# A change to a kernel

A Trainium2 kernel in Tile. Each change is traced through the code before it is run; then its result is given, and at the end why.

## The inputs

From the reference program:

~~~python
D_MODEL = 2048
BATCH = 1
SEQ = 512
DEPTH = 1
CHUNK = 64
MEM_TOKENS = 256
NORM_EPS = 1e-6
GDN_HEAD_DIM = 128
GDN_WIDTH = D_MODEL // 2
GDN_HEADS = GDN_WIDTH // GDN_HEAD_DIM
GDN_CONV = 4
GDN_COLS = 4 * GDN_WIDTH + 2 * GDN_HEADS
RWKV_HEAD_DIM = 64
RWKV_WIDTH = D_MODEL - GDN_WIDTH
RWKV_HEADS = RWKV_WIDTH // RWKV_HEAD_DIM
RWKV_DECAY_RANK = 64
RWKV_AAA_RANK = 64
RWKV_GATE_RANK = 160
RWKV_GN_EPS = 64e-5
RWKV_COLS = 3 * RWKV_WIDTH + RWKV_DECAY_RANK + RWKV_AAA_RANK + RWKV_GATE_RANK
IN_PROJ_COLS = GDN_COLS + RWKV_COLS
XA_HEADS = 4
XA_HEAD_DIM = D_MODEL // XA_HEADS
D_FF = 4 * D_MODEL
kernel_name = "hybrid_gdn_rwkv7_xattn_block"
~~~

The reference program's inputs, by name, type and shape:

~~~text
x: float32 [1, 512, 2048]
mem: float32 [1, 256, 2048]
norm_mix: float32 [1, 2048]
w_in: float32 [1, 2048, 7472]
gdn_conv_w: float32 [1, 4, 3072]
gdn_A_log: float32 [1, 8]
gdn_dt_bias: float32 [1, 8]
gdn_norm_w: float32 [1, 128]
rwkv_mu: float32 [1, 3360]
rwkv_w0: float32 [1, 1024]
rwkv_w2: float32 [1, 64, 1024]
rwkv_a0: float32 [1, 1024]
rwkv_a2: float32 [1, 64, 1024]
rwkv_g2: float32 [1, 160, 1024]
rwkv_k_k: float32 [1, 1024]
rwkv_k_a: float32 [1, 1024]
rwkv_r_k: float32 [1, 16, 64]
rwkv_ln_w: float32 [1, 1024]
rwkv_ln_b: float32 [1, 1024]
w_out: float32 [1, 2048, 2048]
norm_xattn: float32 [1, 2048]
norm_mem: float32 [1, 2048]
xattn_wq: float32 [1, 2048, 2048]
xattn_wk: float32 [1, 2048, 2048]
xattn_wv: float32 [1, 2048, 2048]
xattn_wo: float32 [1, 2048, 2048]
norm_mlp: float32 [1, 2048]
mlp_w_up: float32 [1, 2048, 8192]
mlp_w_down: float32 [1, 8192, 2048]
norm_final: float32 [2048]
~~~

## The kernel

This version passes the check below. Parts that the changes do not touch are left out, as marked.

~~~python
import math
from contextlib import ExitStack
import numpy as np
import concourse.bass as bass
import concourse.tile as tile
from concourse import mybir
F32 = mybir.dt.float32
F32R = mybir.dt.float32r
AF = mybir.ActivationFunctionType
ALU = mybir.AluOpType
AX = mybir.AxisListType
PSUM = bass.MemoryType.PSUM
DRAM = bass.MemoryType.DRAM
P = 128
T = 512
# ... lines 16 to 22 left out
for _n, _w in (("ident", 128), ("ones", 128), ("mA", 128),
               ("lv64", 2 * 64), ("cen", 64), ("sneg", 128), ("mbias", 128),
# ... lines 25 to 37 left out
def constants():
# ... lines 39 to 54 left out
    put("cen", np.tile(np.eye(64) - 1.0 / 64, (2, 1)))
# ... lines 56 to 59 left out
def build(tc, I, out):
    nc = tc.nc
    V, S, GP, PE = nc.vector, nc.scalar, nc.gpsimd, nc.tensor
# ... lines 63 to 66 left out
    pw = es.enter_context(tc.tile_pool(name="pw", bufs=1))
    pa = es.enter_context(tc.tile_pool(name="pa", bufs=1))
# ... lines 69 to 93 left out
    def psb(nm, tag="mx", bufs=2):
        return tile_of(ps, [P, 512], F32, tag, nm, bufs)
    def mm(o, l, r, start=True, stop=True):
        PE.matmul(o, l, r, start=start, stop=stop)
# ... lines 98 to 100 left out
    def split(src, hi, lo, gain=None):
        if gain is None:
            S.copy(hi, src)
# ... lines 104 to 110 left out
    def wraw():
        wcnt[0] += 1
        return tile_of(pw, [P, 1024], F32, "wraw", f"wraw{wcnt[0]}", NWR)
    def wsplit():
        scnt[0] += 1
        return (tile_of(pw, [P, 1024], F32R, "whi", f"whi_{scnt[0]}", NWS),
                tile_of(pw, [P, 1024], F32R, "wlo", f"wlo_{scnt[0]}", NWS))
# ... lines 118 to 123 left out
    def gemm(pt, wsrc, nk, hi, lo):
        for h in range(nk // 8):
            wh, wl = wload(wsrc[:, h * 1024:(h + 1) * 1024] if nk > 8 else wsrc)
            for kk in range(8):
                k = h * 8 + kk
                sl = slice(kk * P, (kk + 1) * P)
                mm(pt, wh[:, sl], hi[k], start=(k == 0), stop=False)
                mm(pt, wh[:, sl], lo[k], start=False, stop=False)
                mm(pt, wl[:, sl], hi[k], start=False, stop=(k == nk - 1))
    clock = dict.fromkeys(("PE", "DVE", "ACT", "POOL", "SP"), 0.0)
    landed, seen, slot, holder, turns = {}, {}, {}, {}, {}
    state = {"table": "", "dma": 0.0, "shape": None}
    CROSS = 150.0
    def tile_of(pool, shape, dt, tag, nm, bufs):
        t = pool.tile(shape, dt, tag=tag, name=nm, bufs=bufs)
        turns[tag] = turns.get(tag, -1) + 1
        slot[t.tensor.name] = (tag, turns[tag] % bufs)
        holder[tag, turns[tag] % bufs] = t.tensor.name
        return t
    def where(a):
        n = a.tensor.name
        k = slot.get(n, n)
        assert holder.get(k, n) == n, (n, holder[k])
        return k
    class Lane:
        def __init__(self, eng, key, wait=0.0, margin=0.0):
            self.eng, self.key, self.slack = eng, key, (wait, margin)
        def __getattr__(self, nm):
            def op(*a, **k):
                aps = [x for x in list(a) + [k[n] for n in sorted(k) if n != "out"] if isinstance(x, bass.AP)]
                out = k["out"] if "out" in k else aps.pop(0)
                return self.key, nm, getattr(self.eng, nm), a, k, out, aps, self.slack
            return op
    SL, SM = Lane(nc.sync, "SP", wait=6000.0), Lane(nc.sync, "SP", margin=2500.0)
    DV, AC, GS, TE, SY = (Lane(e, k) for e, k in ((V, "DVE"), (S, "ACT"), (GP, "POOL"), (PE, "PE"), (nc.sync, "SP")))
    def cost(op):
        eng, nm, _, a, k, out, ins, _ = op
        n = out.free_size()
        if eng == "PE":
            l = ins[0]
            if l.dtype == F32R:
                return n * 0.417 + (13.3 if state["shape"] is None else 120.0)
            sh = (l.partition_size(), l.free_size())
            sw = 0 if state["shape"] == sh or sh == (128, 128) else 100
            if nm == "transpose":
                return sw + (110 if sh[0] > 64 else 40)
            if sh == (64, 64):
                return sw + (32 if op[5].tensor.name[:2] in ("ri", "gi", "pa", "pv", "pu", "pw", "pk") else 59)
            return sw + (115 if sh[0] < 128 and n == 128 else 2 * max(n * 0.84, 114))
        if eng == "DVE":
            if nm == "memset":
                return 60 + 0.3 * n
            if nm == "tensor_scalar":
                return 210 + 0.45 * n
            if nm == "tensor_tensor_scan":
                return 90 + 2.2 * n
            return 190 + 1.05 * n if nm == "scalar_tensor_tensor" else 154 + 1.05 * n
        if eng == "ACT":
            need = {AF.Tanh: "e", AF.Ln: "l", AF.Exp: "e"}.get(a[2] if len(a) > 2 else None)
            return (140 + 0.885 * n + 80 * sum(isinstance(x, bass.AP) for x in k.values())
                    + (40 if len(a) > 2 else 0) + (1283 if need and need != state["table"] else 0))
        if eng == "POOL":
            return 116 + 0.75 * n if nm == "memset" else 235 + 2.3 * n
        return 100.0
    def start(op):
        eng, out = op[0], where(op[5])
        t = clock[eng]
        for b, log in [(where(i), landed) for i in op[6]] + [(out, landed), (out, seen)]:
            x, by = log.get(b, (0.0, eng))
            if eng == "SP" and by == "DMA" and b == out and log is landed:
                continue
            t = max(t, x + op[7][0] + (0.0 if by == eng else CROSS))
        return t
    def issue(op):
        eng, nm, f, a, k, out, ins, slack = op
        t = start(op)
        d = cost(op)
        f(*a, **k)
        if eng == "SP":
            clock[eng] = t + (620 if any(x.tensor.name[:2] in ("bg", "nd") for x in [out] + ins) else 330)
            size = math.prod(out.shape) * 4
            state["dma"] = max(state["dma"], t + 330) + size / 300
            t, eng = max(state["dma"] + 700, t + 2900) + slack[1], "DMA"
        else:
            t += d
            clock[eng] = t
        if eng == "PE":
            state["shape"] = None if ins[0].dtype == F32R else (ins[0].partition_size(), ins[0].free_size())
        if eng == "ACT" and len(a) > 2 and a[2] in (AF.Tanh, AF.Ln, AF.Exp):
            state["table"] = "l" if a[2] == AF.Ln else "e"
        landed[where(out)] = (t, eng)
        for i in ins:
            b = where(i)
            if seen.get(b, (0.0, 0))[0] < t:
                seen[b] = (t, eng)
    events = set()
    chains = []
    def chain(gen, rank, done=None):
        chains.append([gen, rank, done, None, None])
    def after(*ev):
        return lambda: ev in events
    def run():
        while chains:
            best = None
            for c in list(chains):
                while c[3] is None:
                    if c[4] is not None:
                        if not c[4]():
                            break
                        c[4] = None
                    try:
                        r = next(c[0])
                    except StopIteration:
                        chains.remove(c)
                        if c[2] is not None:
                            events.add(c[2])
                        break
                    if callable(r):
                        c[4] = r
                    else:
                        c[3] = r
                if c[3] is None:
                    continue
                t = start(c[3])
                key = (t + (0 if c[3][0] == "PE" else 150 * c[1]), c[1])
                if best is None or key < best[0]:
                    best = (key, c)
            if best is None:
                assert not chains or any(c[4] is None or c[4]() for c in chains), "stuck"
                continue
            c = best[1]
            issue(c[3])
            c[3] = None
    def rsq_(o, x, scale, eps, bias=None):
        yield AC.activation(o, x, AF.Ln, bias=eps, scale=scale)
        if bias is None:
            yield AC.activation(o, o, AF.Exp, scale=-0.5)
        else:
            yield AC.activation(o, o, AF.Exp, scale=-0.5, bias=bias)
    def split_(src, hi, lo, gain=None):
        if gain is None:
            yield AC.copy(hi, src)
            yield DV.tensor_tensor(out=lo, in0=src, in1=hi.bitcast(F32), op=ALU.subtract)
        else:
            yield AC.activation(hi, src, AF.Copy, scale=gain)
            yield DV.scalar_tensor_tensor(out=lo, in0=src, scalar=gain, in1=hi.bitcast(F32),
                                          op0=ALU.mult, op1=ALU.subtract)
    lock = []
    def sums_(pt, which, sq):
        yield lambda: not lock
        lock.append(pt)
        hi, lo = (tile_of(pm, [P, 512], F32R, t, f"{t}_{pt.tensor.name}", 1) for t in ("sumh", "suml"))
        yield from split_(sq, hi, lo)
        yield TE.matmul(pt, which, lo, start=True, stop=False)
        yield TE.matmul(pt, which, hi, start=False, stop=True)
        lock.pop()
    def act_tile(nm, dt=F32R):
        return tile_of(pa, [P, 512], dt, "act", nm, 32)
    mixd = [pd.tile([P, T], F32, name=f"mixd{i}", tag=f"mixd{i}") for i in range(16)]
    KQd = [pd.tile([P, 1024], F32, name=f"kqd{i}", tag=f"kqd{i}") for i in range(16)]
    VOd = [pd.tile([P, 8, 512], F32, name=f"vod{i}", tag=f"vod{i}") for i in range(4)]
    rstd = pc.tile([P, T], F32, name="rstd")
    pm_cm = tc.tile_pool(name="pm", bufs=1)
    pm = pm_cm.__enter__()
    cnt = [0]
    def tl(tag, w=512, bufs=1, shape=None):
        cnt[0] += 1
        return tile_of(pm, shape or [P, w], F32, tag, f"{tag}_{cnt[0]}", bufs)
    NSH = {"sr": 2, "st": 1, "sg": 2}
    def short(w=512, t="sr"):
        return tl(t, 512, NSH[t])[:, 0:w]
    manual = tc.manual_schedule()
    manual.__enter__()
    mem4 = [I["memT"][:, k4 * 4:k4 * 4 + 4, :] for k4 in range(4)]
    NSQ = (50, 51, 52, 53)
    wq = [("w", I["w_in"][n][:, h * 1024:(h + 1) * 1024]) for h in range(2) for n in range(2)]
    for n in range(2, NIN):
# ... lines 301 to 317 left out
    def loader():
        w = nm = 0
        for i, (kind, _) in enumerate(wq):
            yield lambda: i in raws
            if kind == "w":
                if w in (2, 3):
                    hi, lo = (tile_of(pm, [P, 1024], F32R, t, f"w{t}", 1) for t in ("BK", "AR", "GA", "GB")[2 * w - 4:2 * w - 2])
# ... lines 325 to 329 left out
                if w in piece:
                    yield after("piece", w)
# ... lines 332 to 344 left out
    def consts():
# ... lines 346 to 348 left out
        events.add(("consts",))
# ... lines 350 to 352 left out
    def pieces():
        for i in piece:
            halves[i] = hi, lo = wsplit()
            yield from split_(piece[i], hi[:, 0:512], lo[:, 0:512])
            events.add(("piece", i))
    def half(i):
        return lambda: i in halves and (i not in piece or ("piece", i) in events)
# ... lines 360 to 374 left out
    def xsum():
# ... lines 376 to 384 left out
        yield after("consts")
        pt = psb("pss", "scr", 1)
        yield TE.matmul(pt, ones, acc, start=True, stop=True)
# ... lines 388 to 393 left out
    def derived():
        yield DV.tensor_scalar(out=omu, in0=cols("mu"), scalar1=-1.0, scalar2=1.0, op0=ALU.mult, op1=ALU.add)
        for t in (hw0, ha0, hka, hgnw, hconv):
            yield DV.tensor_scalar(out=t, in0=t, scalar1=0.5, scalar2=None, op0=ALU.mult)
        yield after("consts")
        yield DV.tensor_copy(onesr, ones)
        yield DV.memset(bonesr.bitcast(F32), 0.0)
        for h in (slice(0, 64), slice(64, 128)):
            yield DV.tensor_copy(bonesr[h, h], ones[h, h])
    ybuf = [pm.tile([P, 515], F32, name=f"y{i}") for i in range(NY)]
    yfree = list(range(NY))
    ys = {}
    def evict(n, pt):
        yield after("rstd")
        yield lambda: bool(yfree)
        b = yfree.pop(0)
        yield DV.tensor_tensor(out=ybuf[b][:, 3:515], in0=pt, in1=rstd, op=ALU.mult)
        ys[n] = b
        events.add(("py", n))
    def gemm_(pts, his, los, first, nk=KD, left=None):
        w = len(pts)
        for h in range(nk // 8):
            for j in range(w):
                yield half(first + h * w + j)
            for kk in range(8):
                k = h * 8 + kk
                sl = slice(kk * P, (kk + 1) * P)
# ... lines 421 to 423 left out
                for j, pt in enumerate(pts):
                    wh, wl = halves[first + h * w + j]
                    yield TE.matmul(pt, wh[:, sl], his[k], start=(k == 0), stop=False)
                    yield TE.matmul(pt, wh[:, sl], los[k], start=False, stop=False)
                    yield TE.matmul(pt, wl[:, sl], his[k], start=False, stop=(k == nk - 1))
                if left:
                    events.add((left, k))
# ... lines 431 to 433 left out
    def projections():
# ... lines 435 to 438 left out
        for n in range(2, NIN):
            if n == NSQ[3] + 3:
                yield after("macc")
                pt = psb("pms", "mm", 2)
                mc = ybuf[macc[0]]
                yield TE.matmul(pt[:, 0:M], ones, mc[:, 0:M], start=True, stop=False)
                yield TE.matmul(pt[:, 0:M], ones, mc[:, M:2 * M], start=False, stop=True)
                chain(memnorm(pt, mc[:, M:2 * M]), 1)
            if n >= 4:
                yield after("py", n - 2)
# ... lines 449 to 451 left out
        yield after("py", NIN - 2)
        kpt = {}
        for i, (n, h) in enumerate(kpo):
            if h == 0:
                yield after("kp", n - 2) if n >= 2 else after("py", NIN - 1)
# ... lines 457 to 460 left out
            for k in range(8 * h, 8 * h + 8):
                yield lambda: len(mhl) > k
                sl = slice(k % 8 * P, k % 8 * P + P)
                ab = [TE.matmul(pt, wh[:, sl], mhl[k], start=k == 0, stop=k == KD - 1),
                      TE.matmul(pt[:, 0:M], wl[:, sl], mhl[k][:, 0:M], start=False, stop=False)]
# ... lines 466 to 472 left out
        for i in range(2 * KD):
            n, g = i // 2, i % 2
            yield after("kp", KD - 2 + i) if i < 2 else after("kq", i - 2)
# ... lines 476 to 478 left out
            for hh, pt in enumerate(pts):
                for d in range(4):
                    k = g * 8 + hh * 4 + d
                    sl = slice((hh * 4 + d) * P, (hh * 4 + d + 1) * P)
                    ab = [TE.matmul(pt, wh[:, sl], khl[k], start=d == 0, stop=d == 3),
                          TE.matmul(pt[:, 0:M], wl[:, sl], khl[k][:, 0:M], start=False, stop=False)]
# ... lines 485 to 487 left out
    def kevict(n, pt, hi, lo):
        if n == 0:
            yield after("mrs")
        else:
            yield after("kp", n - 1)
        u, t, mw = rstd[:, M:2 * M], ybuf[macc[0]][:, 0:M], ybuf[macc[0]][:, M:2 * M]
        yield AC.copy(u, pt[:, M:2 * M])
        yield DV.tensor_tensor(out=t, in0=pt[:, 0:M], in1=u, op=ALU.add)
        yield DV.tensor_tensor(out=t, in0=t, in1=mw, op=ALU.mult)
        yield from split_(t, hi, lo)
        events.add(("kp", n))
        if n == KD - 1:
            yield after("mrs", 1)
            yfree.append(macc[0])
    def qevict(i, pts):
        yield lambda: bool(yfree)
        b = yfree.pop(0)
        for hh, pt in enumerate(pts):
            o = ybuf[b][:, hh * M:(hh + 1) * M]
            yield AC.copy(o, pt[:, 0:M])
            yield DV.tensor_tensor(out=o, in0=o, in1=pt[:, M:2 * M], op=ALU.add)
        events.add(("kq", i))
        yield SY.dma_start(KQd[i // 2][:, i % 2 * 512:i % 2 * 512 + 512], ybuf[b][:, 0:512])
        yfree.append(b)
    def shiftmix(n, mi, o):
        yield after("py", n)
        y = ybuf[ys[n]]
        yield AC.activation(o, y[:, 2:514], AF.Copy, scale=col("mu", mi))
        yield DV.scalar_tensor_tensor(out=o, in0=y[:, 3:515], scalar=omu[:, mi:mi + 1],
                                      in1=o, op0=ALU.mult, op1=ALU.add)
        yfree.append(ys.pop(n))
    wa = pq.tile([P, T], F32, name="wa")
# ... lines 520 to 522 left out
    def rows():
# ... lines 524 to 526 left out
        g8 = slice(32, 40)
        b8 = slice(64, 72)
        yield after("rstd")
        yield AC.activation(nA, col("alog"), AF.Exp)
        yield DV.tensor_scalar(out=nA, in0=nA, scalar1=-1.0, scalar2=None, op0=ALU.mult)
# ... lines 532 to 534 left out
        yield after("derived")
        yield from shiftmix(0, 0, wa)
        yield AC.activation(wa[0:64, :], wa[0:64, :], AF.Tanh)
        sg1, y2 = tl("gAq"), tl("gkt")
        yield from shiftmix(1, 1, sg1)
        yield AC.activation(sg1, sg1, AF.Tanh, scale=0.5)
        yield DV.tensor_scalar(out=sg1, in0=sg1, scalar1=0.5, scalar2=0.5, op0=ALU.mult, op1=ALU.add)
        yield from split_(sg1, sgh, sgl)
        events.add(("lowrank",))
# ... lines 544 to 546 left out
        yield DV.tensor_scalar(out=y2[0:32, :], in0=y2[0:32, :], scalar1=0.5, scalar2=0.5,
                               op0=ALU.mult, op1=ALU.add)
        yield AC.copy(sst[0:32, :], y2[0:32, :])
        yield AC.copy(sst[64:96, :], y2[0:32, :])
        yield DV.tensor_tensor(out=y2[0:32, :], in0=y2[0:32, :], in1=sst[0:32, :].bitcast(F32), op=ALU.subtract)
        yield AC.copy(sst[32:64, :], y2[0:32, :])
        x_, e_ = short(t="st"), tl("gkn")
        yield DV.tensor_scalar(out=x_[g8, :], in0=y2[g8, :], scalar1=col("dtb")[g8, :], scalar2=None, op0=ALU.add)
        yield DV.scalar_tensor_tensor(out=e_[g8, :], in0=x_[g8, :], scalar=-1.0, in1=x_[g8, :],
                                      op0=ALU.mult, op1=ALU.min)
        yield AC.activation(e_[g8, :], e_[g8, :], AF.Exp)
        yield AC.activation(e_[g8, :], e_[g8, :], AF.Ln, bias=b_one[g8, :])
        yield DV.scalar_tensor_tensor(out=x_[g8, :], in0=x_[g8, :], scalar=0.0, in1=e_[g8, :],
                                      op0=ALU.max, op1=ALU.add)
        yield DV.tensor_scalar(out=x_[g8, :], in0=x_[g8, :], scalar1=nA[g8, :], scalar2=None, op0=ALU.mult)
        yield DV.tensor_tensor_scan(out=R[g8, :], data0=rs128[g8, :], data1=x_[g8, :], initial=0.0,
                                    op0=ALU.mult, op1=ALU.add)
# ... lines 564 to 566 left out
        yield DV.tensor_tensor(out=t3[g8], in0=R3[g8, :, P - 1:P].broadcast_to([8, 4, P]),
                               in1=R3[g8], op=ALU.subtract)
        yield AC.activation(R[96:104, :], tail[g8, :], AF.Exp)
        yield DV.tensor_scalar(out=R[b8, :], in0=R[b8, :], scalar1=0.5, scalar2=0.5, op0=ALU.mult, op1=ALU.add)
        pt = psb("prt", "scg", 1)
        for c in range(4):
            yield TE.transpose(pt[:, c * P:(c + 1) * P], R[:, c * P:(c + 1) * P], ident)
        yield SY.dma_start(Rd, R[32:96, :])
        yield DV.tensor_copy(RT, pt.rearrange("p (c a b) -> p c a b", a=4, b=32)[:, :, 1:4, 0:8])
    hA, hB = HALF = slice(0, 64), slice(64, 128)
    solving = []
    TAU = [0] * 4 + [1] * 4
    def pairs(*lists):
        for i in range(0, max(map(len, lists)), 2):
            for l in lists:
                yield from l[i:i + 2]
# ... lines 583 to 604 left out
    def inverse_blocks(nm, store, m, tags, temps, ready, out, moved=False):
# ... lines 606 to 628 left out
        for t, b in (("T", Td), ("U", Ud)):
            yield SY.dma_start(views(bg[m, t])[1], b)
        for t, dst in (("T", Tm), ("U", Tt)):
            full = views(bg[m, t])[0]
            n = m // 2
            for z in (0, 1):
                if t == "T" or not moved:
                    yield SM.dma_start(dst[HALF[z]], full[:, z * n:z * n + n, :])
                else:
                    for c in (0, n // 2):
                        yield SM.dma_start(dst[HALF[z ^ (c > 0)], c:c + n // 2, :],
                                           full[:, z * n + c:z * n + c + n // 2, :])
        out += [Tm, Tt]
    def inverse_levels(nm, Tm, Tt, N3, tags, big):
# ... lines 643 to 645 left out
        def prod(a, b, out, l, r):
            return TE.matmul(out[HALF[b]], l[HALF[a]], r[HALF[a]], start=True, stop=True)
        for l in range(2):
            mk = K("lv64")[:, l * 64:(l + 1) * 64].unsqueeze(1).broadcast_to([P, 2, 64])
            xt = tl(tags[0])
            X = v(xt)
            px = [psb(f"{nm}x{l}", "mg"), psb(f"{nm}w{l}", "mg")]
            pr = lambda c, r: prod(r, r ^ c // 2, col64(px[c // 2], c % 2), N3[:, c, r * 64:r * 64 + 64], Tm[:, c, :])
            yield from pairs([pr(*x) for x in L], [pr(*x) for x in H])
            for f in (0, 1):
                yield DV.tensor_tensor(out=X[:, f * 2:f * 2 + 2], in0=v(px[f])[:, 0:2], in1=mk, op=ALU.mult)
            A, B = psb(f"{nm}u{l}", "mg"), psb(f"{nm}t{l}", "mg")
            tx = lambda c, a, b, o, n: prod(a, b, col64(o, n), Tt[:, c, :], X[:, c, :])
            xt_ = lambda c, a, b, o, n: prod(a, b, col64(o, n), X[:, c, :], Tt[:, c, :])
            if l == 0:
                yield from pairs([tx(c, r, r, A, 4 + c) for c, r in L] + [xt_(c, r, r, A, c) for c, r in L + H],
                                 [tx(c, 1 - r, r, B, c - 2) for c, r in H])
                yield DV.tensor_tensor(out=Tm[:, 0:2], in0=Tm[:, 0:2], in1=v(A[:, 256:512])[:, 0:2], op=ALU.add)
                yield DV.tensor_tensor(out=Tm[:, 2:4], in0=Tm[:, 2:4], in1=v(B)[:, 0:2], op=ALU.add)
                yield DV.tensor_tensor(out=Tt, in0=Tt, in1=v(A), op=ALU.add)
                for a, b, x in ((hA, hB, 64), (hB, hA, 0)):
                    yield AC.copy(big[b, 2:4, x:x + 64], Tt[a, 2:4])
        yield from pairs([p for c in (0, 1) for p in (tx(c, 0, 0, A, c), xt_(c, 1, 1, A, c))],
                         [p for c in (2, 3) for p in (tx(c, 1, 0, B, c - 2), xt_(c, 0, 1, B, c - 2))])
        for f, pt in ((0, A), (2, B)):
            yield DV.tensor_tensor(out=Tm[hA, f:f + 2], in0=Tm[hA, f:f + 2], in1=v(pt)[hA, 0:2], op=ALU.add)
        for f, pt, x in ((0, A, Tt[hB, 0:2]), (2, B, big[hB, 2:4, 64:128])):
            yield DV.tensor_tensor(out=big[hB, f:f + 2, 64:128], in0=x, in1=v(pt)[hB, 0:2], op=ALU.add)
        ys_ = [prod(0, 1, col64(B, 4 + c), N3[:, c, 64:128], Tm[:, c, :]) for c in range(4)]
        us = [xt_(c, c // 2, 0, (A, B)[c // 2], 2 + c % 2) for c in (0, 2, 1, 3)]
        for p in zip(us, ys_):
            yield from p
        Y = xt[:, 256:512]
        yield DV.tensor_copy(Y[hB], B[hB, 256:512])
        for f, pt, x in ((0, A, Tt[hA, 0:2]), (2, B, big[hA, 2:4, 0:64])):
            yield DV.tensor_tensor(out=big[hA, f:f + 2, 0:64], in0=x, in1=v(pt)[hA, 2:4], op=ALU.add)
        for c in range(4):
            yield TE.matmul(col64(A, 4 + c)[hA], Y[hB, c * 64:(c + 1) * 64], big[hB, c, 64:128], start=True, stop=True)
        yield DV.tensor_copy(big[hA, :, 64:128], v(A[:, 256:512])[hA])
    def rwkv(j):
        base = 3 + 7 * j
        js = slice(j * P, (j + 1) * P)
        lw = tl("lw", P)
        yield SM.dma_start(lw, I["w2a2"][:, js])
        c3 = lambda a: a.rearrange("p (c t) -> p c t", t=64)
        yield after("lowrank")
        yield after("zeros")
        pW, pA = psb(f"pW{j}"), psb(f"pA{j}")
        yield TE.matmul(pW, lw[0:64, :], wa[0:64, :], start=True, stop=True)
        yield TE.matmul(pA, lw[64:128, :], wa[64:128, :], start=True, stop=True)
        tw = short()
        yield AC.activation(tw, pW, AF.Tanh, scale=0.5, bias=hw0[:, j:j + 1])
        tA = tl("tA")
        yield AC.activation(tA, pA, AF.Tanh, scale=0.5, bias=ha0[:, j:j + 1])
        yield DV.tensor_scalar(out=tw, in0=tw, scalar1=-0.5 * C, scalar2=-0.5 * C, op0=ALU.mult, op1=ALU.add)
        Lg = short()
        yield DV.tensor_tensor_scan(out=Lg, data0=K("rst64"), data1=tw, initial=0.0, op0=ALU.mult, op1=ALU.add)
        E1 = tl("E1", shape=[P, 8, 65])
        yield DV.memset(E1[:, :, 0:1], 1.0)
        yield AC.activation(E1[:, :, 1:65], c3(Lg), AF.Exp)
        E2 = tl("E2")
        yield AC.activation(E2, Lg, AF.Exp, scale=-1.0)
        k_ = tl("k")
        yield from shiftmix(base + 1, 4 + 3 * j, k_)
        sq = short()
        yield AC.activation(sq, k_, AF.Square, scale=col("kk", j))
        pn = psb(f"pn{j}")
        yield from sums_(pn, bonesr, sq)
        kp = tl("kp")
        yield DV.tensor_scalar(out=kp, in0=tA, scalar1=-1.0, scalar2=hka[:, j:j + 1], op0=ALU.add, op1=ALU.mult)
        yield DV.scalar_tensor_tensor(out=kp, in0=kp, scalar=1.0, in1=k_, op0=ALU.add, op1=ALU.mult)
        yield from rsq_(sq, pn, 1.0, b_eps6)
        kk = short()
        yield DV.scalar_tensor_tensor(out=kk, in0=k_, scalar=col("kk", j), in1=sq, op0=ALU.mult, op1=ALU.mult)
        r_ = tl("r")
        yield from shiftmix(base, 3 + 3 * j, r_)
        v_ = tl("v")
        yield from shiftmix(base + 2, 5 + 3 * j, v_)
        if j:
            yield after("po", j - 1)
        lam = tl("lam", 8, 2)
        yield DV.tensor_copy(lam.unsqueeze(2), E1[:, :, 64:65])
        BK = tl("BK", shape=[P, 8, 2, 64])
        kE = short()
        yield DV.scalar_tensor_tensor(out=kE, in0=kk, scalar=0.5, in1=E2, op0=ALU.mult, op1=ALU.mult)
        AR = tl("AR", shape=[P, 8, 2, 64])
        yield DV.scalar_tensor_tensor(out=AR[:, :, 0, :], in0=c3(kk), scalar=-1.0, in1=E1[:, :, 0:64],
                                      op0=ALU.mult, op1=ALU.mult)
        yield DV.tensor_tensor(out=AR[:, :, 1, :], in0=c3(r_), in1=E1[:, :, 1:65], op=ALU.mult)
        for h, a, b in ((hA, 0, 1), (hB, 1, 0)):
            yield DV.scalar_tensor_tensor(out=BK[h, :, a, :], in0=c3(tA)[h], scalar=1.0, in1=c3(kE)[h],
                                          op0=ALU.add, op1=ALU.mult)
            yield DV.tensor_tensor(out=BK[h, :, b, :], in0=c3(kp)[h], in1=c3(E2)[h], op=ALU.mult)
        flat = lambda a: a.rearrange("p a b -> p (a b)")
        G = [tl(f"G{nm}", shape=[P, 8, P]) for nm in "AB"]
        GA, GB = G
        for q in range(2):
            pgs = [psb(f"pg{nm}{j}_{q}") for nm in "AB"]
            for c in range(4):
                for pg, h in zip(pgs[::-1], (hB, hA)):
                    yield TE.matmul(pg[:, c * P:(c + 1) * P], flat(BK[h, q * 4 + c]), flat(AR[h, q * 4 + c]),
                                    start=True, stop=True)
            for pg, g in zip(pgs, G):
                yield DV.tensor_tensor(out=g[:, q * 4:q * 4 + 4, :], in0=pg.rearrange("p (c t) -> p c t", t=P),
                                       in1=K("mA").unsqueeze(1).broadcast_to([P, 4, P]), op=ALU.mult)
        def store(full):
            yield SY.dma_start(full[:, 0:8, :], GA[hA, :, 0:64])
            yield SY.dma_start(full[:, 8:16, :], GB[hB, :, 0:64])
        inv = []
        chain(inverse_blocks(f"ri{j}", store, 16, ("k", "r", "E2"), lambda: (short(), short(240)), lambda: True, inv,
                             True), 1, ("ri", j))
        yield DV.scalar_tensor_tensor(out=kp, in0=r_, scalar=col("rk", j), in1=kp, op0=ALU.mult, op1=ALU.mult)
        pb = psb(f"pb{j}")
        yield from sums_(pb, bonesr, kp)
        if j:
            yield after("end", j - 1)
        bon = tl("bon")
        yield DV.tensor_tensor(out=bon, in0=pb, in1=v_, op=ALU.mult)
        events.add(("bon", j))
        CS = [slice(c * 64, (c + 1) * 64) for c in range(8)]
        L4, H4 = [(h, c) for c in range(4) for h in (0, 1)], [(h, c) for c in range(4, 8) for h in (0, 1)]
        def prod(a, b, out, l, r):
            return TE.matmul(out[HALF[b]], l[HALF[a]], r[HALF[a]], start=True, stop=True)
        Kt = tl("Kt")
        pks = [psb(f"pk{nm}_{j}") for nm in "AB"]
        for c in range(8):
            for h, pk in zip((hB, hA), pks[::-1]):
                yield TE.transpose(pk[:, CS[c]], flat(BK[h, c]), ident[h, h])
        for h, x, y, pk in ((hA, 0, hB, pks[0]), (hB, 64, hA, pks[1])):
            yield AC.copy(BTz[h, :, x:x + 64], c3(pk)[h, 0:7])
            yield AC.copy(Kt[y], pk[y])
        if j:
            yield after("end", j - 1)
        pv = psb(f"pv{j}")
        pat = [psb(f"pat{j}"), psb(f"pau{j}", "scr", 1)]
        tr = lambda h, c: prod(h, h ^ TAU[c], pat[TAU[c]][:, CS[c % 4]], AR[:, c, 0, :], ident[:, HALF[h]])
        vs = [prod(h, 1 - h, pv[:, CS[c]], v_[:, CS[c]], K("cen")) for h, c in L4 + H4]
        yield from pairs([tr(*x) for x in L4], vs)
        yield from (tr(*x) for x in H4)
        UV = tl("BK", shape=[P, 2, 512])
        U, VV = UV[:, 0], UV[:, 1]
        yield AC.copy(VV, pv)
        At = tl("kp")
        for f in (0, 1):
            yield AC.copy(At[:, f * 256:f * 256 + 256], pat[f][:, 0:256])
        pak, pkv = [psb(f"pak{j}"), psb(f"pal{j}", "scr", 1)], psb(f"pkv{j}")
        kv = lambda h, c: prod(1 - h, 1 - h ^ (1 - TAU[c]), pak[1 - TAU[c]][:, CS[c % 4]], G[h][:, c, 0:64], VV[:, CS[c]])
        yield from pairs([kv(*x) for x in H4], [kv(*x) for x in L4] +
                         [prod(1 - h, h, pkv[:, CS[c]], Kt[:, CS[c]], VV[:, CS[c]]) for h, c in (L4 + H4)[:14]])
        AkV = tl("tA")
        for f in (0, 1):
            yield AC.copy(AkV[:, f * 256:f * 256 + 256], pak[1 - f][:, 0:256])
        Qs = tl("Qs")
        yield DV.tensor_tensor(out=c3(Qs)[:, 1:8], in0=c3(pkv)[:, 0:7],
                               in1=lam[:, 0:7].unsqueeze(2).broadcast_to([P, 7, 64]), op=ALU.mult)
        lg = tl("lg", 2 * P)
        yield SL.dma_start(lg[:, 0:P], I["g2a"][:, js])
        for r in range(3):
            yield SL.dma_start(lg[r * 32:r * 32 + 32, P:2 * P], I["g2b"][:, js])
        yield after("ri", j)
        Tt = inv[1]
        Tm = inv[0]
        for l in range(2):
            X = c3(tl("k"))
            mk = K("lv64")[:, l * 64:(l + 1) * 64].unsqueeze(1).broadcast_to([P, 4, 64])
            px = [psb(f"ri{j}x{l}"), psb(f"ri{j}w{l}")]
            pr = lambda h, c: prod(h, h ^ TAU[c], px[TAU[c]][:, CS[c % 4]], G[h][:, c, 0:64], Tm[:, c, :])
            yield from pairs([pr(*x) for x in L4], [pr(*x) for x in H4])
            for f in (0, 1):
                yield DV.tensor_tensor(out=X[:, f * 4:f * 4 + 4], in0=c3(px[f])[:, 0:4], in1=mk, op=ALU.mult)
            p2 = psb(f"ri{j}u{l}")
            up = [prod(h ^ TAU[c], h ^ TAU[c], p2[:, CS[c]], X[:, c, :], Tt[:, c, :]) for h, c in L4 + H4]
            if l == 0:
                p1 = [psb(f"ri{j}s{l}", "scr", 1), psb(f"ri{j}t{l}")]
                pr = lambda h, c: prod(h ^ TAU[c], h, p1[TAU[c]][:, CS[c % 4]], Tt[:, c, :], X[:, c, :])
                yield from pairs([pr(*x) for x in L4] + up, [pr(*x) for x in H4])
                for f in (0, 1):
                    c = slice(f * 4, f * 4 + 4)
                    yield DV.tensor_tensor(out=Tm[:, c], in0=Tm[:, c], in1=c3(p1[f])[:, 0:4], op=ALU.add)
            else:
                pov = psb(f"pov{j}")
# ... lines 827 to 833 stand in the diff
        l, r = ([p for x in z for p in pr(*x)] for z in (L4, H4))
        yield from pairs(l[0::2] + l[5::2], r[0::2] + r[1::2])
        for h in (0, 1):
            for f in (0, 1):
                c = slice(f * 4 or 1, f * 4 + 4)
                yield AC.copy(WTz[HALF[h], c.start - 1:c.stop - 1, h * 64:h * 64 + 64],
                              c3(pq_[f])[HALF[h], c.start - f * 4 + 4:8])
        for f in (0, 1):
            yield DV.tensor_copy(U[:, f * 256:f * 256 + 256], pq_[f][:, 0:256])
        if j < 7:
            chain(rwkv(j + 1), 3)
        lgs = tile_of(pm, [P, 3 * P], F32R, "lgs", f"lgs{j}", 1)
        yield AC.copy(lgs[0:96, 0:2 * P], lg[0:96, :])
        yield AC.copy(lgs[96:128, 0:P], lg[96:128, 0:P])
        yield DV.tensor_tensor(out=lgs[:, 2 * P:3 * P], in0=lg[:, 0:P], in1=lgs[:, 0:P].bitcast(F32), op=ALU.subtract)
        yield DV.tensor_tensor(out=lgs[64:96, P:2 * P], in0=lg[64:96, P:2 * P], in1=lgs[64:96, P:2 * P].bitcast(F32),
                               op=ALU.subtract)
        for c in range(7):
            if c > 0:
                p1 = psb(f"rs1_{j}_{c}", "scr", 1)
                yield TE.matmul(p1[:, 0:64], WTz[:, c - 1, :], Qs[:, CS[c]], start=True, stop=True)
                yield DV.tensor_tensor(out=U[:, CS[c]], in0=p1[:, 0:64], in1=U[:, CS[c]], op=ALU.add)
            p3 = psb(f"rs3_{j}_{c}", "scr", 1)
            lm, nx = lam[:, c:c + 1], CS[c + 1]
            if c > 0:
                yield DV.scalar_tensor_tensor(out=Qs[:, nx], in0=Qs[:, CS[c]], scalar=lm, in1=Qs[:, nx],
                                              op0=ALU.mult, op1=ALU.add)
            yield TE.matmul(p3[:, 0:64], BTz[:, c, :], U[:, CS[c]], start=True, stop=True)
            yield DV.scalar_tensor_tensor(out=Qs[:, nx], in0=p3[:, 0:64], scalar=lm, in1=Qs[:, nx],
                                          op0=ALU.mult, op1=ALU.add)
        p1 = psb(f"rs1_{j}_7", "scr", 1)
# ... lines 865 to 878 stand in the diff
        pvr = psb(f"pvr{j}", "scr", 1)
        yield from sums_(pvr, bonesr, sq)
        yield from rsq_(sq, pvr, 1.0 / 64, b_gn)
        pg = psb(f"pgt{j}", "scr", 1)
        gh, gl, gs = lgs[:, 0:P], lgs[:, 2 * P:3 * P], lgs[0:96, P:2 * P]
        for n, (l, r) in enumerate(((gh, sgh), (gh, sgl), (gl, sgh), (gs, sst[0:96]))):
            yield TE.matmul(pg, l, r, start=n == 0, stop=n == 3)
        yield DV.tensor_tensor(out=cen, in0=cen, in1=sq, op=ALU.mult)
        yield AC.activation(cen, cen, AF.Identity, scale=col("lnw", j), bias=col("lnb", j))
        yield DV.tensor_tensor(out=cen, in0=cen, in1=bon, op=ALU.add)
        yield DV.tensor_tensor(out=cen, in0=pg, in1=cen, op=ALU.mult)
        events.add(("end", j))
        yield SL.dma_start(mixd[8 + j], cen)
    def gdn(h):
        base = 3 + 7 * h + 3
        gsh = lambda w=512: short(w, "sg")
        c3 = lambda a: a.rearrange("p (c t) -> p c t", t=P)
        def conv(i, s, tag):
            yield after("py", base + i)
            y = ybuf[ys[base + i]]
            a = tl(tag)
            cv = lambda i: hconv[:, (s * 8 + h) * 4 + i:(s * 8 + h) * 4 + i + 1]
            yield AC.activation(a, y[:, 0:512], AF.Copy, scale=cv(0))
            for n in range(1, 4):
                yield DV.scalar_tensor_tensor(out=a, in0=y[:, n:n + 512], scalar=cv(n), in1=a,
                                              op0=ALU.mult, op1=ALU.add)
            yfree.append(ys.pop(base + i))
            t = gsh()
            yield AC.activation(t, a, AF.Tanh)
            yield DV.scalar_tensor_tensor(out=a, in0=t, scalar=1.0, in1=a, op0=ALU.add, op1=ALU.mult)
            return a
        def normed(x, bias, tag, nm):
            sq = gsh()
            yield AC.activation(sq, x, AF.Square)
            pn = psb(f"gn{h}_{nm}", "mg")
            yield from sums_(pn, onesr, sq)
            yield from rsq_(sq, pn, 1.0, b_eps6, bias)
            xn = tl(tag)
            yield DV.tensor_tensor(out=xn, in0=x, in1=sq, op=ALU.mult)
            return xn
        yield after("rows")
        yield after("zeros")
# ... lines 921 to 928 left out
        for c in range(4):
            cs = slice(c * P, (c + 1) * P)
            yield DV.scalar_tensor_tensor(out=E[:, cs], in0=E[:, cs], scalar=RT[:, c, 0, h:h + 1],
# ... lines 932 to 934 left out
        yield GS.tensor_tensor(out=c3(Es), in0=c3(E), in1=K("sneg").unsqueeze(1).broadcast_to([P, 4, P]), op=ALU.mult)
        kn = yield from normed(k_, None, "gkn", 0)
        kb = tl("gk")
        yield DV.tensor_tensor(out=kb, in0=kn, in1=B, op=ALU.mult)
        pkk = psb(f"pkk{h}", "mg")
        for c in range(4):
            cs = slice(c * P, (c + 1) * P)
            yield TE.matmul(pkk[:, cs], kn[:, cs], kb[:, cs], start=True, stop=True)
        NTm = Es
        yield DV.tensor_tensor(out=NTm, in0=pkk, in1=Es, op=ALU.mult)
        def store(full):
            yield SY.dma_start(full[:, 0:4, :], c3(NTm)[hA, :, 0:64])
            yield SY.dma_start(full[:, 4:8, :], c3(NTm)[hB, :, 64:128])
        inv = []
        chain(inverse_blocks(f"gi{h}", store, 8, ("gkn", "gk", "gqn"), lambda: (tl("sgi"), tl("sgj", 240)),
                             after("gq", h), inv, moved=True), 1, ("gi", h))
# ... lines 951 to 953 left out
        yield DV.tensor_tensor(out=wd, in0=kb, in1=EG, op=ALU.mult)
        yield DV.tensor_tensor(out=qd, in0=qn, in1=EG, op=ALU.mult)
        pqk = psb(f"pqk{h}", "mg")
        for c in range(4):
            cs = slice(c * P, (c + 1) * P)
            yield TE.matmul(pqk[:, cs], kn[:, cs], qn[:, cs], start=True, stop=True)
        Aq = tl("gAq")
        yield DV.tensor_tensor(out=Aq, in0=pqk, in1=E, op=ALU.mult)
        pkt = psb(f"pkt{h}", "mg")
        for c in range(4):
            cs = slice(c * P, (c + 1) * P)
            yield TE.transpose(pkt[:, cs], kn[:, cs], ident)
        kt = tl("gkt")
        yield DV.tensor_tensor(out=c3(kt), in0=c3(pkt), in1=RT[:, :, 2, h:h + 1].broadcast_to([P, 4, P]), op=ALU.mult)
        events.add(("gq", h))
        v_ = yield from conv(2, 2, "gv")
        pvt = psb(f"pvt{h}", "mg")
        for c in range(4):
            cs = slice(c * P, (c + 1) * P)
            yield TE.transpose(pvt[:, cs], v_[:, cs], ident)
        vb = tl("gv")
        yield DV.tensor_tensor(out=c3(vb), in0=c3(pvt), in1=RT[:, :, 1, h:h + 1].broadcast_to([P, 4, P]), op=ALU.mult)
        yield after("py", base + 3)
        z = ybuf[ys[base + 3]][:, 3:515]
        zt = gsh()
        yield AC.activation(zt, z, AF.Tanh, scale=0.5)
        zs = tl("gz")
        yield DV.scalar_tensor_tensor(out=zs, in0=zt, scalar=1.0, in1=z, op0=ALU.add, op1=ALU.mult)
        yfree.append(ys.pop(base + 3))
        yield after("gi", h)
        Tm, Tt = inv
        N3 = c3(NTm)
        yield from inverse_levels(f"gi{h}", Tm, Tt, N3, ("gkn", "gk", "gqn"), TtG)
        vns, Ss = tl("gE"), tl("gEG")
        for c in range(4):
            cs = slice(c * P, (c + 1) * P)
            r1 = vb[:, cs]
            if c > 0:
                p1 = psb(f"gs1_{h}_{c}", "scg", 1)
                yield TE.matmul(p1[:, 0:P], wd[:, cs], Ss[:, cs], start=True, stop=True)
                r1 = short(P, "sg")
                yield DV.tensor_tensor(out=r1, in0=vb[:, cs], in1=p1[:, 0:P], op=ALU.subtract)
            p2 = psb(f"gs2_{h}_{c}", "scg", 1)
            yield TE.matmul(p2[:, 0:P], TtG[:, c, :], r1, start=True, stop=True)
            yield DV.tensor_copy(vns[:, cs], p2[:, 0:P])
# ... lines 999 to 1001 left out
            yield TE.matmul(p3[:, 0:P], kt[:, cs], vns[:, cs], start=True, stop=True)
            nx = slice((c + 1) * P, (c + 2) * P)
            if c == 0:
                yield DV.tensor_copy(Ss[:, nx], p3[:, 0:P])
            else:
                yield DV.scalar_tensor_tensor(out=Ss[:, nx], in0=Ss[:, cs], scalar=eg[:, c:c + 1], in1=p3[:, 0:P],
                                              op0=ALU.mult, op1=ALU.add)
        po = psb(f"gpo{h}", "scg", 1)
        for c in range(4):
            cs = slice(c * P, (c + 1) * P)
            yield TE.matmul(po[:, cs], vns[:, cs], Aq[:, cs], start=True, stop=c == 0)
            if c > 0:
                yield TE.matmul(po[:, cs], Ss[:, cs], qd[:, cs], start=False, stop=True)
        o = tl("gkt")
        yield AC.copy(o, po)
# ... lines 1017 to 1021 left out
        yield DV.tensor_tensor(out=o, in0=o, in1=sq, op=ALU.mult)
        yield DV.scalar_tensor_tensor(out=o, in0=o, scalar=hgnw, in1=zs, op0=ALU.mult, op1=ALU.mult)
# ... lines 1024 to 1029 left out
    def squares(k4, raw):
# ... lines 1031 to 1041 left out
        if k4 == 3:
            events.add(("macc",))
    def memory(k4, raw):
        for i in range(4):
            k = 4 * k4 + i
            yield after("x", k // 2)
# ... lines 1048 to 1050 left out
    def memnorm(pt, mw):
        yield from rsq_(mw, pt[:, 0:M], 1.0 / 2048, b_eps6)
        events.add(("mrs",))
        yield lambda: all(("py", i) in events for i in range(NIN))
        yield AC.copy(mrs, mw)
        events.add(("mrs", 1))
    issue(pieceload(0))
    issue(xload(0))
    issue(pieceload(1))
    issue(xload(1))
    issue(rawload(0))
    issue(rawload(1))
    for k in range(2, 6):
        issue(xload(k))
    issue(rawload(2))
    for k in range(6, XA):
        issue(xload(k))
# ... lines 1068 to 1091 left out
    HA, HB = slice(0, M), slice(M, 2 * M)
    comb = [[None] * 8 for _ in range(7)]
    B11, T1, T2, T3, T4, B22, B21 = range(7)
    def put(i, k, src):
        t = comb[i][k]
        S.copy(t[:, HA], src)
# ... lines 1098 to 1114 left out
    def strassen(nm, pool, src, ks, done, used=None, first=False, wide=(), sums=None):
        w = len(ks) * P
        def raw(p_, tag, bufs, i):
            cnt[0] += 1
            r = p_.tile([P, 1024], F32, tag=tag, name=f"{tag}_{cnt[0]}", bufs=bufs)[:, 0:w] \
                if p_ is pw else p_.tile([P, pool[1]], F32, tag=tag, name=f"{tag}_{cnt[0]}", bufs=bufs)[:, 0:w]
# ... lines 1121 to 1123 left out
        def product(i, tag, a):
            cnt[0] += 1
            hi = pw.tile([P, 1024], F32R, tag="whi", name=f"whi{cnt[0]}", bufs=NWS)[:, 0:w]
            lo = pw.tile([P, 1024], F32R, tag="wlo", name=f"wlo{cnt[0]}", bufs=NWS)[:, 0:w]
# ... lines 1128 to 1131 left out
            for zs in (range(last), range(last, last + 1)) if first else (range(last + 1),):
                for z in zs:
                    k, sl = ks[z], slice(z * P, z * P + P)
# ... lines 1135 to 1148 left out
        def add(o, a, b, op=ALU.add):
            V.tensor_tensor(out=o, in0=a, in1=b, op=op)
# ... lines 1151 to 1154 left out
        a11 = raw(pw, "wraw", NWR, 0)
        if first:
            a12, a22 = raw(pw, "wraw", NWR, 3), raw(pw, "wraw", NWR, 2)
            a21 = wraw2(1)
        else:
            a21 = raw(pw, "wraw", NWR, 1)
# ... lines 1161 to 1164 left out
        S.copy(u1, p1[0])
# ... lines 1166 to 1221 left out
    def vmultiply(s):
        kind, n, h = vsteps[s]
        wh, wl = wts.pop(s)
        if kind == "v":
# ... lines 1226 to 1228 left out
            for k in range(h * 8, h * 8 + 8):
                sl = slice(k % 8 * P, k % 8 * P + P)
# ... lines 1231 to 1238 left out
        for mt in range(2):
            for e in range(2):
                d = h * 2 + e
                sl = slice(e * 512, e * 512 + 512)
# ... lines 1243 to 1247 left out
    def leave(s):
# ... lines 1249 to 1251 left out
        if kind == "v":
# ... lines 1253 to 1257 left out
            S.copy(u, pt[:, M:2 * M])
# ... lines 1259 to 1262 left out
        for mt, pt in enumerate(banks.pop(n)):
            ev = sl2()
            S.copy(ev, pt)
# ... lines 1266 to 1276 left out
    for s in range(64):
# ... lines 1278 to 1291 left out
        for t, x in srcs:
            S.copy(t[:, HA], x)
# ... lines 1294 to 1311 left out
    for p in range(8):
# ... lines 1313 to 1337 left out
        strassen(f"op{p}", (pz, 1024), [I["w_out"][p, i] for i in range(4)], list(range(8)), gained, used,
# ... lines 1339 to 1357 left out
    def attend(pt, wh, wl, half):
        for kk in range(4 * half, 4 * half + 4):
            sl = slice(kk * P, (kk + 1) * P)
# ... lines 1361 to 1363 left out
    for g in range(2):
        banks = (("mm", 2), ("mg", 2), ("mg", 2), ("mm", 2)), (("scr", 1), ("scg", 1), ("mm", 2), ("mm", 2))
        pts = [psb(f"sc{g}_{t}", *banks[g][t]) for t in range(4)]
        for n2 in range(8):
            cnt[0] += 1
            raw = pw.tile([P, 1024], F32, tag="wraw", name=f"kqr{cnt[0]}", bufs=NWR)
            for i in range(2):
                nc.sync.dma_start(raw[:, i * 512:(i + 1) * 512], KQd[2 * n2 + i][:, g * 512:(g + 1) * 512])
            wh = pw.tile([P, 1024], F32R, tag="whi", name=f"kqh{cnt[0]}", bufs=NWS)
            wl = pw.tile([P, 1024], F32R, tag="wlo", name=f"kql{cnt[0]}", bufs=NWS)
# ... lines 1374 to 1405 left out
        for e in range(2):
            for mt in range(2):
                pt = psb(f"ptr{g}_{e}_{mt}")
                for t in range(4):
                    PE.transpose(pt[:, t * P:(t + 1) * P], probs[t * 2 + e][:, mt * P:(mt + 1) * P], ident)
                kk = (g * 2 + e) * 2 + mt
                S.copy(phi[kk], pt)
# ... lines 1413 to 1444 left out
    pu_cm = tc.tile_pool(name="pu", bufs=1, reuse_waits="tile")
    pu = pu_cm.__enter__()
    uhl = [], []
    def usplit(f):
# ... lines 1449 to 1452 left out
        else:
            r = pu.tile([P, T], F32, tag="ur", name=f"ur{f}", bufs=1)
# ... lines 1455 to 1465 left out
    for p in range(32):
# ... lines 1467 to 1483 left out
        strassen(f"up{p}", (pu, 1024), [I["w_up"][p, i] for i in range(4)], list(range(8)), square, used, p == 0,
# ... lines 1485 to 1498 left out
    def multiply(s):
# ... lines 1500 to 1503 left out
        for k in range(8):
            sl = slice(k * P, k * P + P)
# ... lines 1506 to 1562 left out
def layout(inputs):
# ... lines 1564 to 1581 left out
    for j in range(8):
        s = slice(j * P, (j + 1) * P)
# ... lines 1584 to 1587 left out
    def put(name, arr, rows=slice(0, P)):
# ... lines 1589 to 1610 left out
    put("dtb", a["gdn_dt_bias"][0].reshape(8, 1), slice(32, 40))
    put("alog", a["gdn_A_log"][0].reshape(8, 1), slice(32, 40))
# ... lines 1613 to 1647 left out
~~~

## The check

Each version is built for the chip and then run in the instruction-level simulator with its race detector on. The run must end, and the outputs must be finite and agree with the reference within bounds. A version can fail by a data race, a semaphore race, a deadlock, NaN or inf, wrong values, a read of memory that it has not written, or a refusal by the build. The simulator fills memory that was never written with NaN and refuses most reads of bytes that still belong to an earlier tile. Tile gives a tile its slot at its first write; tiles of one tag take their slots in the order in which the code first writes them, while other ready work may be reordered; a deadlock over slots is found when the kernel is built.

## Change 1, to the kernel above

~~~diff
--- before.py
+++ after.py
@@ -827,7 +827,9 @@
                 yield from pairs(up, [prod(1 - h, h, pov[:, CS[c]], VV[:, CS[c]], G[h][:, c, 64:128]) for h, c in L4 + H4])
             yield DV.tensor_tensor(out=Tt, in0=Tt, in1=c3(p2), op=ALU.add)
         ov = tl("Kt")
-        yield AC.copy(ov, pov)
+        SWAP = ((slice(0, P), slice(0, P), slice(0, 256)), (hA, hB, slice(256, 512)), (hB, hA, slice(256, 512)))
+        for o, i, c in SWAP:
+            yield AC.copy(ov[i if c.start else o, c], pov[o, c])
         pq_ = [psb(f"pu{j}"), psb(f"pwt{j}")]
         pr = lambda h, c: (prod(h ^ TAU[c], h, pq_[TAU[c]][:, CS[c % 4]], Tt[:, c, :], AkV[:, CS[c]]),
                            prod(h ^ TAU[c], h, pq_[TAU[c]][:, CS[c % 4 + 4]], At[:, CS[c]], Tt[:, c, :]))
@@ -865,14 +867,16 @@
         yield TE.matmul(p1[:, 0:64], WTz[:, 6, :], Qs[:, CS[7]], start=True, stop=True)
         yield DV.tensor_tensor(out=U[:, CS[7]], in0=p1[:, 0:64], in1=U[:, CS[7]], op=ALU.add)
         po = psb(f"po{j}", "scr", 1)
-        for c in range(7, 0, -1):
-            for a in HALF:
-                yield TE.matmul(po[a, CS[c]], Qs[a, CS[c]], AR[a, c, 1, :], start=c == 7, stop=False)
-        for c in range(8):
-            for a, g in zip(HALF, G):
-                yield TE.matmul(po[a, CS[c]], U[a, CS[c]], g[a, c, 64:128], start=False, stop=c == 7)
+        oq = lambda h, c: TE.matmul(po[HALF[h ^ TAU[c]], CS[c]], Qs[HALF[h], CS[c]], AR[HALF[h], c, 1, :],
+                                    start=c == 7, stop=False)
+        ou = lambda h, c: TE.matmul(po[HALF[h ^ TAU[c]], CS[c]], U[HALF[h], CS[c]], G[h][HALF[h], c, 64:128],
+                                    start=False, stop=c == 7)
+        of = lambda f, *cs: [f(h, c) for c in cs for h in (0, 1)]
+        yield from pairs(of(oq, 7, 6, 5, 4), of(oq, 3, 2, 1) + of(ou, 0))
+        yield from pairs(of(ou, 4, 5, 6, 7), of(ou, 1, 2, 3))
         cen = short(t="st")
-        yield DV.tensor_tensor(out=cen, in0=po, in1=ov, op=ALU.add)
+        for o, i, c in SWAP:
+            yield DV.tensor_tensor(out=cen[o, c], in0=po[i, c], in1=ov[i, c], op=ALU.add)
         events.add(("po", j))
         sq = tl("Qs")
         yield AC.activation(sq, cen, AF.Square)
~~~

### Trace

1. The diff, hunk by hunk.
 - Hunk 1: one `AC.copy(ov, pov)` becomes three copies over `SWAP`. They write SBUF tile `ov` (tag `Kt`) from PSUM tile `pov`: columns 0:256 straight, columns 256:512 with halves exchanged.
 - Hunk 2a: the 14 `Qs`×`AR` and 16 `U`×`G` matmuls into `po` (tag `scr`, bufs 1, one bank) get output half `h ^ TAU[c]` and a new order through `pairs`.
 - Hunk 2b: one DVE add becomes three, writing `cen` from `po[i, c]` and `ov[i, c]`.
 - No tag, pool size or explicit semaphore changes.

2. Does the first copy loop fill all of `ov`, with the right halves?
 - Trip 1: `c = slice(0, 256)`, `c.start` is 0, so `ov[0:128, 0:256] = pov[0:128, 0:256]`.
 - Trip 2: `o = hA, i = hB`, so `ov[hB, 256:512] = pov[hA, 256:512]`.
 - Trip 3: `ov[hA, 256:512] = pov[hB, 256:512]`.
 All 512 columns on 128 partitions are written, and `pov` was written for `L4 + H4`, meaning every chunk and both halves. ScalarE reads PSUM and writes SBUF in fp32. A shift from one half to the other is also made by the printed `AC.copy(big[b, 2:4, x:x + 64], Tt[a, 2:4])`. Nothing unwritten is read here.

3. Do the new names disturb later code? `o`, `i`, `c` are rebound in the generator. `pr`, `oq` and `ou` take `h` and `c` as parameters, and later loops set `c` afresh. `of` builds op tuples before yielding, but `po` and every operand tile exist by then. `pairs` accepts lists. Names are sound.

4. Are the values in `po` and `cen` consistent?
 `TAU` is 0 for chunks 0 to 3 and 1 for 4 to 7.
 - Chunk 2: `h = 0` writes `po[hA, 128:192]` from rows `hA`. The add reads it straight.
 - Chunk 5: `h = 0` writes `po[hB, 320:384]` from rows `hA`. The second add gives `cen[hA, 256:512] = po[hB, ...] + ov[hB, ...]`, and `ov[hB, ...]` holds `pov[hA, ...]`.
 - Chunk 7, `h = 1`: `po[hA]`, read into `cen[hB]` with `ov[hA]`, which holds `pov[hB]`.
 The arithmetic is therefore what the old code computed. Each DVE add has one PSUM input and one SBUF input starting in the same half, so neither the two-PSUM-input rule nor the two-SBUF-quadrant hang applies.

5. Are the accumulation flags still right? The order from the first `pairs` is: (oq 7, h0), (oq 7, h1), (oq 3, h0), (oq 3, h1), (oq 6, h0), (oq 6, h1), (oq 2, ·), (oq 5, ·), (oq 1, ·), (oq 4, ·), (ou 0, ·).
 `start=c == 7` is set on the first two. They write `po[hB]` and `po[hA]`, so the bits of all four quadrants of the bank are cleared before any other write. Columns 192:256 of chunk 3 then find clear bits and are overwritten; the `ou` writes find set bits and add. Chunk 0 has no `oq` and is overwritten by `ou 0`.
 The second `pairs` gives ou 4, 1, 5, 2, 6, 3, 7, so `stop` falls on the last two. The sums come out right as long as each write lands.

6. Which row tile writes which half of the one bank? Before, `po[a, CS[c]]` came from `Qs[a, ...]` and `U[a, ...]`: rows 0:64 wrote only partitions 0:64, and rows 64:128 only 64:128. Now:
 - (oq 7, h0): rows 0:64, output `po[hB, 448:512]`.
 - (oq 7, h1): rows 64:128, output `po[hA, 448:512]`.
 - (oq 3, h0): rows 0:64, output `po[hA, 192:256]`.
 - (oq 3, h1): rows 64:128, output `po[hB, 192:256]`.
 The second and third are neighbours in the order. They use different row tiles, the same column tile, and the same bank in quadrants 0 and 1. The first and fourth do the same in quadrants 2 and 3.

7. Does anything order the second and third? Both are TensorE instructions on one queue. The Trainium skill's PSUM page says that different row tiles cannot access one PSUM bank at the same time, that software must synchronise them, and that two such writes of one tiling mode to one bank and quadrant raise `PSUM_COLLISION`, with 64 columns well above the four-column case. The TensorE page says that matmuls in distinct row groups run concurrently, starting about 4 ns apart; completing in program order does not keep their PSUM writes out of the same cycle. Tile gives two TensorE instructions queue order only, so it places no wait across row tiles. The operands `Qs`, `AR` and `U` impose no wait between these two either: (oq 3, h0) reads data ready long before, from chunk 3 of the scan. The question stays open in the code's disfavour.

8. Is the hazard peculiar to `po`, or does another product do it?
 - `pat[TAU[c]]`, `px[TAU[c]]`, `p1[TAU[c]]`, `pq_[TAU[c]]` and `pak[1 - TAU[c]]` use two banks, so each bank has one row tile per half.
 - `p2` is always row equals column; `pov`, `pv` and `pkv` are always crossed.
 - In `inverse_levels`, the last product writes `col64(A, 4 + c)[hA]` from rows `hB`, after `A[hA]` had rows `hA`, but it reads `Y`, which a DVE copy made after the preceding products, so a wait stands between.
 Only `po` now mixes both mappings in one bank with no wait. `pairs` alternates chunks of `TAU` 1 and 0, so the conflict recurs: (oq 3, h1) rows 64:128 to `hB`, then (oq 6, h0) rows 0:64 to `hB`. At the end, (ou 3, h1) is followed by (ou 7, h0), both to `hB`.

9. Remaining places. The three adds all precede `events.add(("po", j))`, so the next head's writes to `po`'s slot and to `ov` still follow the reads. `sq` squares a fully written `cen`. No deadlock or space growth appears.

10. Forecast. The arithmetic, flags, coverage and operand rules hold. What fails is the pair (oq 7, h1) then (oq 3, h0): different row tiles writing one bank and quadrant with no semaphore, in every head. The expected first failure is an unordered PSUM bank conflict. Some doubt remains whether the detector follows row tiles within one engine.

Verdict before the run: it fails with a data race (chance of passing: 13 in 100).

### Result

The version failed with a data race.

~~~text
PsumBankConflict: PSUM bank conflict (core 0): PE WRITE(po0_1767) and the earlier PE WRITE(po0_1767) both use PSUM bank 4, partitions 0-31, and nothing orders them: the earlier instruction is PE instruction #844 and engine PE is only synchronized with PE instructions through #835. PSUM collision: two Tensor Engine matmuls from different row tiles (stationary operands at SBUF partitions 64 and 0, tiling mode 64x64) write the same PSUM bank quadrant (partitions 0-63 and 0-63) without ordering. The PE array runs different row tiles of one tiling mode concurrently; on trn2 this is NRT error 1004 (PSUM_COLLISION) at 4 or more fp32 columns per matmul and silently wrong sums at 1-2 columns.
Prior Instruction I-1769 :  PE Matmult out=[dt.float32@po0_1767_set+448:[[512, 64], [1, 64]]] in=[dt.float32@AR_60_854_set+66496:[[1024, 64], [1, 64]], dt.float32@Qs_75_1160_set+33216:[[512, 64], [1, 64]]] start_tensor_calc=True stop_tensor_calc=False tile_size=(64, 64) tile_position=(64, 0) 
Current Instruction I-1770 :  PE Matmult out=[dt.float32@po0_1767_set+192:[[512, 64], [1, 64]]] in=[dt.float32@AR_60_854_set+448:[[1024, 64], [1, 64]], dt.float32@Qs_75_1160_set+192:[[512, 64], [1, 64]]] start_tensor_calc=False stop_tensor_calc=False tile_size=(64, 64) tile_position=(0, 0) 
~~~

## Trying a fix

Steps 6 and 7 found this: I-1769 is (oq 7, h1), row tile 64, columns 448 onward; I-1770 is (oq 3, h0), row tile 0, columns 192 onward, both in bank 4, partitions 0-63. Each `TAU` mapping needs its own bank, plus a handshake guarding the shared `mx` slots.

~~~diff
--- before.py
+++ after.py
@@ -722,4 +722,5 @@
         v_ = tl("v")
         yield from shiftmix(base + 2, 5 + 3 * j, v_)
+        events.add(("mxfree", j))
         if j:
             yield after("po", j - 1)
@@ -867,9 +868,11 @@
         yield TE.matmul(p1[:, 0:64], WTz[:, 6, :], Qs[:, CS[7]], start=True, stop=True)
         yield DV.tensor_tensor(out=U[:, CS[7]], in0=p1[:, 0:64], in1=U[:, CS[7]], op=ALU.add)
-        po = psb(f"po{j}", "scr", 1)
-        oq = lambda h, c: TE.matmul(po[HALF[h ^ TAU[c]], CS[c]], Qs[HALF[h], CS[c]], AR[HALF[h], c, 1, :],
-                                    start=c == 7, stop=False)
-        ou = lambda h, c: TE.matmul(po[HALF[h ^ TAU[c]], CS[c]], U[HALF[h], CS[c]], G[h][HALF[h], c, 64:128],
-                                    start=False, stop=c == 7)
+        if j < 7:
+            yield after("mxfree", j + 1)
+        po = [psb(f"po{j}", "scr", 1), psb(f"pox{j}")]
+        oq = lambda h, c: TE.matmul(po[TAU[c]][HALF[h ^ TAU[c]], CS[c]], Qs[HALF[h], CS[c]], AR[HALF[h], c, 1, :],
+                                    start=c in (3, 7), stop=False)
+        ou = lambda h, c: TE.matmul(po[TAU[c]][HALF[h ^ TAU[c]], CS[c]], U[HALF[h], CS[c]], G[h][HALF[h], c, 64:128],
+                                    start=False, stop=c in (3, 7))
         of = lambda f, *cs: [f(h, c) for c in cs for h in (0, 1)]
         yield from pairs(of(oq, 7, 6, 5, 4), of(oq, 3, 2, 1) + of(ou, 0))
@@ -877,5 +880,5 @@
         cen = short(t="st")
         for o, i, c in SWAP:
-            yield DV.tensor_tensor(out=cen[o, c], in0=po[i, c], in1=ov[i, c], op=ALU.add)
+            yield DV.tensor_tensor(out=cen[o, c], in0=po[c.start // 256][i, c], in1=ov[i, c], op=ALU.add)
         events.add(("po", j))
         sq = tl("Qs")
~~~

Chunks 0 to 3 stay straight in `scr`, chunks 4 to 7 crossed in `mx`, so each bank half sees one row tile; oq 3 and oq 7 come first in their banks and clear them. No bank is added. The new risk is the handshake: head j waits until head j + 1 has finished its early `mx` tiles, which need later projections. A cycle, or another `mx` user, could hide in left-out lines, but the printed dependencies show none. Chance of passing: 80 in 100.

The patched version passed the check.

The run confirms that the patched version passes the simulator's check; it was not run on a chip. The patch cures the fault: each bank half is now written from one row tile, and the interleaving of straight and crossed products stays. It gives up some freedom of order: for heads 0 to 6 the products into `po` are issued only after the next head has issued the work on its early `mx` tiles and its mixes into `r_` and `v_`. That no left-out line uses `mx` harmfully was a guess. The `mxfree` handshake was not tested alone, so its need is not proven.

## Why change 1 failed

The rule is in the Trainium skill's PSUM page: matmuls of different row tiles of one tiling mode must not write one bank and quadrant unordered, and queue order is not enough. Before the change `po[a, CS[c]]` took its operands from rows `a` alone, so each half of the bank had one row tile.

A chip would be harmed: at 64 columns the skill page reports error 1004.

The trace in hindsight. The forecast was right. Steps 6 and 7 decided it, and both hold. Recounted, the 14 and 16 matmuls, the interleaving 7, 3, 6, 2, 5, 1, 4 and the output halves agree with the code. Step 10's doubt "whether the detector follows row tiles within one engine" is settled: it does. Its "in every head" follows from the code, which builds each head alike; the message shows head 0 only. Step 8 cleared `inverse_levels` although the definitions of `L` and `H` there are left out; the printed calls support it, and the patched version, which leaves those products alone, passed.

To carry over. When a change lets matmuls from more than one row tile write the same quadrant of one PSUM bank, list the row tile of each write to each quadrant in issue order; two different row tiles of one tiling mode there need a real wait or an explicit drain between them, or separate banks.
